# Conv-mixer front end: start-up loads, PE warm-up, activation-table preloads, interleaving of tensor work and layer-norm statistics

A Trainium2 kernel in raw Bass, reviewed for correctness before it was run.

## The reference

~~~python
import jax, jax.numpy as jnp
from jax import lax
import numpy as np
D_MODEL = 1024
BATCH = 1
SEQ = 512
DEPTH = 2
N_MIXERS = 2
CONV_CH = D_MODEL
CONV_KERNEL = 31
GMLP_CHUNK = 128
GMLP_GROUPS = 8
GMLP_DFF = 2 * D_MODEL
GMLP_HALF = GMLP_DFF // 2
GMLP_GROUP_CH = GMLP_HALF // GMLP_GROUPS
FFN_HIDDEN = 2816
FFN_CONV = 3
DEEPNORM_ALPHA = (2.0 * DEPTH) ** 0.25
DEEPNORM_BETA = (8.0 * DEPTH) ** -0.25
LN_EPS = 1e-5
N_CONV_LAYERS = (DEPTH + 1) // 2
N_GMLP_LAYERS = DEPTH // 2
kernel_name = "hybrid_conformer_gmlp_deepnorm"
def layer_norm(x, g, b):
    xf = x.astype(jnp.float32)
    mu = jnp.mean(xf, axis=-1, keepdims=True)
    xc = xf - mu
    var = jnp.mean(xc * xc, axis=-1, keepdims=True)
    y = xc * lax.rsqrt(var + LN_EPS)
    return (y * g.astype(jnp.float32) + b.astype(jnp.float32)).astype(x.dtype)
def causal_depthwise_conv(x, w, b):
    k, c = w.shape
    y = lax.conv_general_dilated(
        x, w[:, None, :].astype(x.dtype), window_strides=(1,), padding=[(k - 1, 0)],
        dimension_numbers=("NWC", "WIO", "NWC"), feature_group_count=c)
    return y + b
def conformer_conv_module(x, w_in, b_in, w_dw, b_dw, ln_g, ln_b, w_out, b_out):
    h = x @ w_in + b_in
    a, gate = jnp.split(h, 2, axis=-1)
    h = a * jax.nn.sigmoid(gate)
    h = causal_depthwise_conv(h, w_dw, b_dw)
    h = jax.nn.silu(layer_norm(h, ln_g, ln_b))
    return h @ w_out + b_out
def chunked_spatial_gating(x, w_in, b_in, ln_g, ln_b, w_s, b_s, w_out, b_out):
    bsz, t, _ = x.shape
    z = jax.nn.gelu(x @ w_in + b_in, approximate=False)
    u, v = jnp.split(z, 2, axis=-1)
    v = layer_norm(v, ln_g, ln_b)
    n_chunks = t // GMLP_CHUNK
    v = v.reshape(bsz, n_chunks, GMLP_CHUNK, GMLP_GROUPS, GMLP_GROUP_CH)
    mask = jnp.tril(jnp.ones((GMLP_CHUNK, GMLP_CHUNK), dtype=bool))
    w_causal = jnp.where(mask[None], w_s, jnp.zeros((), w_s.dtype))
    s = jnp.einsum("gts,bnsgc->bntgc", w_causal, v) + b_s.T[:, :, None]
    s = s.reshape(bsz, t, GMLP_HALF)
    return (u * s) @ w_out + b_out
def conv_ffn(x, w_up, b_up, w_dw, b_dw, w_down, b_down):
    h = x @ w_up + b_up
    h = causal_depthwise_conv(h, w_dw, b_dw)
    g, val = jnp.split(h, 2, axis=-1)
    return (jax.nn.silu(g) * val) @ w_down + b_down
def setup_inputs(seed: int = 0) -> dict:
    key = jax.random.key(seed)
    ks = iter(jax.random.split(key, 32))
    def nrm(shape, std):
        return jax.random.normal(next(ks), shape, jnp.float32) * std
    def xavier_out(shape):
        fan_in, fan_out = shape[-2], shape[-1]
        return nrm(shape, DEEPNORM_BETA * (2.0 / (fan_in + fan_out)) ** 0.5)
    na, nb, d = N_CONV_LAYERS, N_GMLP_LAYERS, D_MODEL
    inp = {}
    inp["x"] = nrm((BATCH, SEQ, d), 1.0)
    inp["conv_w_in"] = nrm((na, d, 2 * CONV_CH), d ** -0.5)
    inp["conv_b_in"] = nrm((na, 2 * CONV_CH), 0.02)
    inp["conv_w_dw"] = nrm((na, CONV_KERNEL, CONV_CH), CONV_KERNEL ** -0.5)
    inp["conv_b_dw"] = nrm((na, CONV_CH), 0.02)
    inp["conv_ln_g"] = 1.0 + nrm((na, CONV_CH), 0.05)
    inp["conv_ln_b"] = nrm((na, CONV_CH), 0.02)
    inp["conv_w_out"] = xavier_out((na, CONV_CH, d))
    inp["conv_b_out"] = nrm((na, d), 0.02)
    inp["gmlp_w_in"] = nrm((nb, d, GMLP_DFF), d ** -0.5)
    inp["gmlp_b_in"] = nrm((nb, GMLP_DFF), 0.02)
    inp["gmlp_ln_g"] = 1.0 + nrm((nb, GMLP_HALF), 0.05)
    inp["gmlp_ln_b"] = nrm((nb, GMLP_HALF), 0.02)
    inp["gmlp_w_s"] = nrm((nb, GMLP_GROUPS, GMLP_CHUNK, GMLP_CHUNK), 0.5 * GMLP_CHUNK ** -0.5)
    inp["gmlp_b_s"] = 1.0 + nrm((nb, GMLP_GROUPS, GMLP_CHUNK), 0.1)
    inp["gmlp_w_out"] = xavier_out((nb, GMLP_HALF, d))
    inp["gmlp_b_out"] = nrm((nb, d), 0.02)
    inp["ffn_w_up"] = nrm((DEPTH, d, 2 * FFN_HIDDEN), d ** -0.5)
    inp["ffn_b_up"] = nrm((DEPTH, 2 * FFN_HIDDEN), 0.02)
    inp["ffn_w_dw"] = nrm((DEPTH, FFN_CONV, 2 * FFN_HIDDEN), FFN_CONV ** -0.5)
    inp["ffn_b_dw"] = nrm((DEPTH, 2 * FFN_HIDDEN), 0.02)
    inp["ffn_w_down"] = xavier_out((DEPTH, FFN_HIDDEN, d))
    inp["ffn_b_down"] = nrm((DEPTH, d), 0.02)
    inp["norm1_g"] = 1.0 + nrm((DEPTH, d), 0.05)
    inp["norm1_b"] = nrm((DEPTH, d), 0.02)
    inp["norm2_g"] = 1.0 + nrm((DEPTH, d), 0.05)
    inp["norm2_b"] = nrm((DEPTH, d), 0.02)
    return inp
def reference(x, conv_w_in, conv_b_in, conv_w_dw, conv_b_dw, conv_ln_g, conv_ln_b,
              conv_w_out, conv_b_out, gmlp_w_in, gmlp_b_in, gmlp_ln_g, gmlp_ln_b,
              gmlp_w_s, gmlp_b_s, gmlp_w_out, gmlp_b_out, ffn_w_up, ffn_b_up,
              ffn_w_dw, ffn_b_dw, ffn_w_down, ffn_b_down, norm1_g, norm1_b,
              norm2_g, norm2_b):
    for i in range(DEPTH):
        j = i // N_MIXERS
        if i % N_MIXERS == 0:
            y = conformer_conv_module(x, conv_w_in[j], conv_b_in[j], conv_w_dw[j], conv_b_dw[j],
                                      conv_ln_g[j], conv_ln_b[j], conv_w_out[j], conv_b_out[j])
        else:
            y = chunked_spatial_gating(x, gmlp_w_in[j], gmlp_b_in[j], gmlp_ln_g[j], gmlp_ln_b[j],
                                       gmlp_w_s[j], gmlp_b_s[j], gmlp_w_out[j], gmlp_b_out[j])
        x = layer_norm(DEEPNORM_ALPHA * x + y, norm1_g[i], norm1_b[i])
        y = conv_ffn(x, ffn_w_up[i], ffn_b_up[i], ffn_w_dw[i], ffn_b_dw[i],
                     ffn_w_down[i], ffn_b_down[i])
        x = layer_norm(DEEPNORM_ALPHA * x + y, norm2_g[i], norm2_b[i])
    return x
_drawn_inputs = setup_inputs
def setup_inputs(seed=0):
    import zlib
    import numpy as np
    out = dict(_drawn_inputs(seed))
    spreads = {}
    factors = {'conv_b_in': 8.0,
     'conv_b_dw': 6.127,
     'conv_ln_g': 4.127,
     'conv_ln_b': 8.0,
     'conv_b_out': 4.019,
     'gmlp_b_in': 8.0,
     'gmlp_ln_g': 8.0,
     'gmlp_ln_b': 42.643,
     'gmlp_b_out': 4.05,
     'ffn_b_up': 5.427,
     'ffn_b_dw': 5.555,
     'ffn_b_down': 2.798,
     'gmlp_b_s': 2.877}
    for name, (base, spread) in spreads.items():
        noise = np.random.default_rng([zlib.crc32(name.encode()), seed]).standard_normal(out[name].shape)
        drawn = base * np.exp(spread * noise) if base else spread * noise
        out[name] = __import__('jax').numpy.asarray(drawn.astype(out[name].dtype))
    for name, factor in factors.items():
        out[name] = (out[name] * factor).astype(out[name].dtype)
    return out
~~~

## The kernel before

This version passed the check below.

Parts that the change does not touch are left out, as marked.

~~~python
import concourse.bass as bass
from concourse import mybir
P = 128
D = 1024
SEQ = 512
DEPTH = 2
NT = SEQ // P
KD = D // P
HID = 2816
KH = HID // P
HALF = 512
TAPS = 31
PAD = TAPS - 1
FTAPS = 3
FPAD = FTAPS - 1
GROUPS = 8
ALPHA = (2.0 * DEPTH) ** 0.25
EPS = 1e-5
UNIT = 1024
U_CONV_IN = 0
U_CONV_OUT = U_CONV_IN + 2 * KD
U_UP0 = U_CONV_OUT + KD
U_DOWN0 = U_UP0 + 2 * KH
U_GV = U_DOWN0 + KH
U_GU = U_GV + KD
U_GOUT = U_GU + KD
U_UP1 = U_GOUT + KD
U_DOWN1 = U_UP1 + 2 * KH
UNITS = U_DOWN1 + KH
RAW = 4
RING = 4
LEAD = 3
LAST = 4
EARLY = (U_UP0, U_GV, U_UP1)
IS_EARLY = [any(e <= u < e + RING for e in EARLY) for u in range(UNITS)]
IN_RING = [u for u in range(UNITS) if not IS_EARLY[u]]
PE_TAPS = [11] * (KD - 1) + [16]
DV_TAPS = [TAPS - n for n in PE_TAPS]
C_CIN_B = 0
C_CDW_W = C_CIN_B + 2 * KD
C_CDW_B = C_CDW_W + KD * TAPS
C_CLN_G = C_CDW_B + KD
C_CLN_B = C_CLN_G + KD
C_GU_B = C_CLN_B + KD
C_FUP_B = C_GU_B + KD
C_FDW_W = C_FUP_B + DEPTH * KH * 2
C_FDW_B = C_FDW_W + DEPTH * KH * 2 * FTAPS
NPAR = C_FDW_B + DEPTH * KH * 2
(R_N1G, R_N1B, R_N2G, R_N2B, R_N3G, R_N3B, R_N4G, R_N4B, R_BO1, R_BO2, R_BO3, R_BO4,
 R_GVB, R_GLG, R_GLB, R_GBS, NROW) = range(17)
def build_trunk(nc, x_tm_d, x_fm_d, weights_d, params_d, rows_d, spatial_d, out_d):
    f32 = mybir.dt.float32
    f32r = mybir.dt.float32r
    ALU = mybir.AluOpType
    ACT = mybir.ActivationFunctionType
    base = (nc.sbuf_base + 63) // 64 * 64
    at = [base]
    def place(name, shape, dt, offset=None):
        size = 4
        for n in shape[1:]:
            size *= n
        if offset is None:
            offset = at[0]
            at[0] += (size + 31) // 32 * 32
        return nc.alloc_sbuf_tensor_at(name, shape, dt, offset=offset)
    raw = place("raw", [P, RAW, UNIT], f32)
    wh = place("wh", [P, RING, UNIT], f32r)
    wl = place("wl", [P, RING, UNIT], f32r)
    xh = place("xh", [P, KD, SEQ], f32r)
    xl = place("xl", [P, KD, SEQ], f32r)
    res = place("res", [P, NT, D], f32)
    par = place("par", [P, NPAR], f32)
    brow = place("brow", [P, D], f32)
    ident = place("ident", [P, P], f32)
    half_m = place("half_m", [P, NT], f32)
    stats = place("stats", [P, NT, 3, 6], f32)
    mv = place("mv", [P, NT, 2], f32)
    veps = place("veps", [P, NT], f32)
    rstd = place("rstd", [P, NT], f32)
    sums = place("sums", [P, NT, 2], f32)
    negm = place("negm", [P, NT], f32)
    sqs = place("sqs", [P, NT], f32)
    s0 = at[0]
    at[0] += 2 * 2080 + 4 * 2048
    grow = place("grow", [P, D], f32, s0)
    brow_n = place("brow_n", [P, D], f32, s0 + 4096)
    bsrow = place("bsrow", [P, GROUPS, P], f32, s0 + 8192)
    gpad = place("gpad", [P, FPAD + SEQ], f32, s0)
    vpad = place("vpad", [P, FPAD + SEQ], f32, s0 + 2080)
    gacc = place("gacc", [P, SEQ], f32, s0 + 4160)
    vacc = place("vacc", [P, SEQ], f32, s0 + 4160 + 2048)
    prod = place("prod", [P, SEQ], f32, s0 + 4160 + 4096)
    h0 = at[0]
    hh = place("hh", [P, KH, SEQ], f32r)
    hl = place("hl", [P, KH, SEQ], f32r)
    assert at[0] <= nc.sbuf_usable_end, (at[0], nc.sbuf_usable_end)
    hend = at[0]
    at[0] = h0
    CW = PAD + SEQ
    xraw = place("xraw", [P, KD, SEQ], f32)
    glu = place("glu", [P, 2, CW], f32)
    gluh = place("gluh", [P, 2, CW], f32r)
    glul = place("glul", [P, 2, CW], f32r)
    sig = place("sig", [P, SEQ], f32)
    acc = place("acc", [P, 2, SEQ], f32)
    cbuf = place("cbuf", [P, 2, SEQ], f32)
    dwl = place("dwl", [P, KD * TAPS], f32)
    dwh = place("dwh", [P, KD * TAPS], f32r)
    diagh = [place(f"diagh{b}", [P, PE_TAPS[KD - 2 + b], P], f32r) for b in range(2)]
    diagl = [place(f"diagl{b}", [P, PE_TAPS[KD - 2 + b], P], f32r) for b in range(2)]
    ctm = place("ctm", [P, NT, D], f32)
    slb = place("slb", [P, 2, SEQ], f32)
    assert at[0] <= hend
    eh = place("eh", [P, RING, UNIT], f32r, h0 + 4096)
    el = place("el", [P, RING, UNIT], f32r, h0 + 49152)
    scaled = place("scaled", [P, D], f32, h0)
    squares = place("squares", [P, D], f32, h0 + 20480)
    wsraw = place("wsraw", [P, GROUPS, P], f32, h0)
    vh = place("vh", [P, NT, D], f32r, h0 + 4096)
    uu = place("uu", [P, KD, SEQ], f32, h0 + 20480)
    gvrow = place("gvrow", [P, D], f32, h0 + 36864)
    glg = place("glg", [P, D], f32, h0 + 36864 + 4096)
    glb = place("glb", [P, D], f32, h0 + 36864 + 8192)
    vl = place("vl", [P, NT, D], f32r, h0 + 49152)
    vtm = place("vtm", [P, NT, D], f32, h0 + 65536)
    wsh = place("wsh", [P, GROUPS, P], f32r, h0 + 81920)
    wsl = place("wsl", [P, GROUPS, P], f32r, h0 + 81920 + 4096)
    ps = nc.alloc_psum_tensor("ps", [P, 8, 512], f32)
    sem = nc.alloc_semaphore
    raw_in = [sem(f"raw_in{i}") for i in range(RAW)]
    xfm_in = [sem(f"xfm_in{i}") for i in range(KD)]
    xtm_in = sem("xtm_in")
    par_in = sem("par_in")
    bo_in = sem("bo_in")
    norm_in = sem("norm_in")
    gv_in = sem("gv_in")
    gm_in = sem("gm_in")
    out_done = sem("out_done")
    const_ok = sem("const_ok")
    w_hi = sem("w_hi")
    w_lo = sem("w_lo")
# ... lines 142 to 155 left out
    conv_c = sem("conv_c")
    ct_pe = sem("ct_pe")
    ct_ok = sem("ct_ok")
    zc = sem("zc")
    zt = sem("zt")
    sl = sem("sl")
# ... lines 162 to 174 left out
    PAD_TAPS = 2 * 2 * FTAPS
# ... lines 176 to 189 left out
    sp_b = sem("sp_b")
    us_s = sem("us_s")
    us_hi = sem("us_hi")
    us_lo = sem("us_lo")
    blk_of = [0, NT - 1, 3 * (NT - 1), 4 * (NT - 1)]
    X0 = KD
    XC = X0 + KD
    XN = [XC + 2 * NT * (n + 1) for n in range(3)]
    B0 = [0, 0, 4, 4]
    B1 = [4, 4, 0, 0]
    def split_at(u):
        if IS_EARLY[u]:
            q = (u - max(e for e in EARLY if e <= u)) % RING
            return eh[:, q, :], el[:, q, :]
        q = IN_RING.index(u) % RING
        return wh[:, q, :], wl[:, q, :]
    def wait_split(eng, u):
        if u == U_UP0:
            eng.wait_ge(w_used, U_CONV_OUT + 4)
        elif u == U_GV:
            eng.wait_ge(w_used, U_GV - LAST)
        elif u == U_UP1:
            eng.wait_ge(sp, GROUPS)
        elif not IS_EARLY[u] and IN_RING.index(u) >= RING:
            eng.wait_ge(w_used, IN_RING[IN_RING.index(u) - RING] + 1)
    block = nc.Block()
    block.__enter__()
    @block.sync
    def _(eng):
        def load(slot, unit):
            eng.dma_start(raw[:, slot, :], weights_d[bass.ds(unit, 1), :, :].rearrange("o p n -> p (o n)")
                          ).then_inc(raw_in[slot], 16)
        load(0, 0)
        load(1, 1)
        eng.dma_start(par[:, :], params_d).then_inc(par_in, 16)
        load(2, 2)
        load(3, 3)
        eng.wait_ge(x_lo, KD)
        eng.dma_start(brow[:, :], rows_d[R_BO1:R_BO1 + 1, :].partition_broadcast(P)).then_inc(bo_in, 16)
        for t in range(NT):
            eng.dma_start(res[:, t, :], x_tm_d[t * P:(t + 1) * P, :]).then_inc(xtm_in, 16)
        eng.dma_start(grow[:, :], rows_d[R_N1G:R_N1G + 1, :].partition_broadcast(P)).then_inc(norm_in, 16)
        eng.dma_start(brow_n[:, :], rows_d[R_N1B:R_N1B + 1, :].partition_broadcast(P)).then_inc(norm_in, 16)
        with eng.Fori(1, UNITS // RAW) as i:
            for s in range(RAW):
                eng.wait_ge(w_lo, i * RAW + (s - RAW + 1))
                load(s, i * RAW + s)
        for t in range(NT):
            eng.wait_ge(x_ok, 3 * NT + t + 1)
            eng.dma_start(out_d[t * P:(t + 1) * P, :], res[:, t, :]).then_inc(out_done, 16)
        eng.wait_ge(out_done, 16 * NT)
    @block.gpsimd
    def _(eng):
        def root(k, t, n):
            eng.wait_ge(eps_ok, k + 1)
            eng.tensor_tensor(rstd[:, t:t + n], veps[:, t:t + n], half_m[:, t:t + n], ALU.pow).then_inc(rstd_ok, 1)
        def mixer_root(k, seen, t, n):
            eng.wait_ge(var_ok, seen)
            eng.tensor_scalar(veps[:, t:t + n], mv[:, t:t + n, 1], EPS, None, ALU.add).then_inc(eps_ok, 1)
            root(k, t, n)
        def norm_root(k, seen, t):
            eng.wait_ge(sq_ok, seen)
            eng.tensor_scalar(veps[:, t:t + 1], sqs[:, t:t + 1], 1.0 / D, EPS, ALU.mult, ALU.add).then_inc(eps_ok, 1)
            root(k, t, 1)
        eng.memset(half_m[:, :], -0.5).then_inc(const_ok, 1)
        eng.memset(ident[:, :], 0.0).then_inc(const_ok, 1)
        eng.wait_ge(const_ok, 2)
        eng.affine_select(out=ident[:, :], in_=ident[:, :], compare_op=ALU.not_equal, fill=1.0, base=0,
                          pattern=[[-1, P]], channel_multiplier=1).then_inc(const_ok, 1)
        eng.wait_ge(xtm_in, 16 * NT)
        eng.wait_ge(bo_in, 16)
        for t in range(NT):
            eng.tensor_scalar(res[:, t, :], res[:, t, :], ALPHA, None, ALU.mult).then_inc(res_mul, 1)
            eng.wait_ge(res_mul, t + 1)
            eng.tensor_tensor(res[:, t, :], res[:, t, :], brow[:, :], ALU.add).then_inc(res0_ok, 1)
        mixer_root(0, 1, 0, NT)
        for n in range(2):
            for t in range(NT):
                norm_root(1 + n * NT + t, n * NT + t + 1, t)
        eng.wait_ge(gm_in, 16 * 4)
        eng.affine_select(out=wsraw[:, :, :], in_=wsraw[:, :, :], compare_op=ALU.is_ge, fill=0.0,
                          base=0, pattern=[[0, GROUPS], [1, P]], channel_multiplier=-1).then_inc(ws_m, 1)
        for t in range(NT):
            mixer_root(1 + 2 * NT + t, t + 2, t, 1)
        for n in range(2, 4):
            for t in range(NT):
                norm_root(1 + (n + 1) * NT + t, n * NT + t + 1, t)
    @block.scalar
    def _(eng):
        def his(units):
            for u in units:
                if u < UNITS:
                    wait_split(eng, u)
                    eng.wait_ge(raw_in[u % RAW], 16 + u // RAW * 16)
                    eng.activation(split_at(u)[0], raw[:, u % RAW, :], ACT.Copy).then_inc(w_hi, 1)
        def row(dst, r, s):
            eng.dma_start(dst, rows_d[r:r + 1, :].partition_broadcast(P)).then_inc(s, 16)
        def norm_rows(n):
            row(grow[:, :], R_N1G + 2 * n, norm_in)
            row(brow_n[:, :], R_N1B + 2 * n, norm_in)
        for k in range(KD):
            eng.dma_start(xraw[:, k, :], x_fm_d[:, k, :]).then_inc(xfm_in[k], 16)
        for k in range(KD):
            eng.wait_ge(xfm_in[k], 16)
            eng.activation(xh[:, k, :], xraw[:, k, :], ACT.Copy).then_inc(x_hi, 1)
            if k == 0:
                his([0])
        his(range(1, LEAD))
        eng.wait_ge(par_in, 16)
        eng.wait_ge(const_ok, 3)
        def diagonals(j):
            if j == 0:
                eng.wait_ge(dw_ok, 2)
            if j >= 2:
                eng.wait_ge(dw_pe, j - 1)
            for q in range(PE_TAPS[j]):
                c = j * TAPS + DV_TAPS[j] + q
                eng.activation(diagh[j % 2][:, q, :], ident[:, :], ACT.Copy, scale=par[:, C_CDW_W + c:C_CDW_W + c + 1])
                last = eng.activation(diagl[j % 2][:, q, :], ident[:, :], ACT.Copy, scale=dwl[:, c:c + 1])
            last.then_inc(diag, 1)
        def ct_out(j):
            eng.wait_ge(ct_pe, j + 1)
            eng.activation(ctm[:, :, j * P:(j + 1) * P],
                           ps[:, 6 + j % 2, :].rearrange("p (t n) -> p t n", t=NT), ACT.Copy).then_inc(ct_ok, 1)
        diagonals(0)
        for j in range(KD):
            his([2 * j + LEAD])
            eng.wait_ge(w_used, 2 * j + 1)
            if j >= 1:
                eng.wait_ge(glu_s, j)
            b = C_CIN_B + KD + j
            eng.activation(sig[:, :], ps[:, 2 * j % 4, :], ACT.Sigmoid, bias=par[:, b:b + 1]).then_inc(gate_s, 1)
            eng.wait_ge(glu_s, j + 1)
            if j >= 2:
                eng.wait_ge(dw_pe, j - 1)
            eng.activation(gluh[:, j % 2, PAD:CW], glu[:, j % 2, PAD:CW], ACT.Copy).then_inc(glu_hi, 1)
            his([2 * j + 1 + LEAD])
            if j >= 2:
                ct_out(j - 2)
            if j + 1 < KD:
                diagonals(j + 1)
        eng.wait_ge(res0_ok, NT)
        row(brow[:, :], R_BO2, bo_in)
        ct_out(KD - 2)
        ct_out(KD - 1)
        ahead = {0: U_CONV_OUT + 3, 3: U_CONV_OUT + 4, 5: U_CONV_OUT + 5, 7: U_CONV_OUT + 6}
        for k in range(KD):
            eng.wait_ge(zt, k + 1)
            if k >= 2:
                eng.wait_ge(x_lo, X0 + k - 1)
            eng.activation(slb[:, k % 2, :], ps[:, 4 + k % 2, :], ACT.Silu, scale=par[:, C_CLN_G + k:C_CLN_G + k + 1],
                           bias=par[:, C_CLN_B + k:C_CLN_B + k + 1]).then_inc(sl, 1)
            eng.wait_ge(sl, k + 1)
            eng.activation(xh[:, k, :], slb[:, k % 2, :], ACT.Copy).then_inc(x_hi, 1)
            if k in ahead:
                his([ahead[k]])
        his([U_CONV_OUT + 7])
        his(range(U_UP0, U_UP0 + RING))
        def squared(n, t):
            eng.wait_ge(mean_ok, n * NT + t + 1)
            eng.activation(squares[:, :], res[:, t, :], ACT.Square, bias=negm[:, t:t + 1],
                           accum_out=sqs[:, t:t + 1]).then_inc(sq_ok, 1)
        def block_hi(n, t):
            for q in range(2):
                eng.wait_ge(xt, 2 * (n * NT + t) + q + 1)
                eng.activation(xh[:, 4 * q:4 * q + 4, t * P:(t + 1) * P],
                               ps[:, B0[n] + 2 * (t % 2) + q, :].rearrange("p (k n) -> p k n", k=4), ACT.Copy).then_inc(x_hi, 1)
        def norm(n):
            for t in range(NT - 1):
                squared(n, t)
            if n < 3:
                for t in range(NT - 1):
                    block_hi(n, t)
            squared(n, NT - 1)
            if n < 3:
                block_hi(n, NT - 1)
        def ffn_up(layer, u0, bank0):
            first_tap = PAD_TAPS * (layer + 1) + 6 * KH * layer
            slot0 = IN_RING.index(u0 + RING) % RING
            def tile(i, q, ahead):
# ... lines 370 to 372 left out
                for v, (buf, signal) in enumerate(((gpad, g_in), (vpad, v_in))):
                    eng.wait_ge(w_used, i * 4 + (u0 + 2 * q + v + 1))
                    eng.wait_ge(tap, i * 12 + (done - 3 + 3 * v))
                    c = pair * 2 + (C_FUP_B + 2 * KH * layer + v)
                    eng.activation(buf[:, FPAD:], ps[:, bank0 + 2 * q + v, :], ACT.Identity,
                                   bias=par[:, bass.ds(c, 1)]).then_inc(signal, 1)
                    if v == 0:
                        ahead(2 * q + 1)
                eng.wait_ge(tap, i * 12 + (done + 3))
                eng.activation(gacc[:, :], gacc[:, :], ACT.Silu).then_inc(gs, 1)
                eng.wait_ge(pr, pair + (layer * KH + 1))
                eng.activation(hh[:, bass.ds(pair, 1), :].rearrange("p o n -> p (o n)"), prod[:, :], ACT.Copy).then_inc(h_hi, 1)
            for q in range(2):
                tile(0, q, lambda c: his([u0 + c + LEAD] if c else []))
            with eng.Fori(1, KH // 2) as i:
                def ahead(c):
# ... lines 389 to 399 left out
        norm_rows(1)
        his(range(U_DOWN0 + LEAD, U_GV + RING))
        norm(1)
        eng.wait_ge(w_used, U_GV)
# ... lines 404 to 410 left out
        for h in range(2):
            for t in range(NT):
                eng.wait_ge(v_ev, h * NT + t + 1)
                eng.activation(vtm[:, t, h * HALF:(h + 1) * HALF], vtm[:, t, h * HALF:(h + 1) * HALF], ACT.Gelu).then_inc(v_gelu, 1)
                if h == 0:
                    his([U_GV + 4 + t])
            if h == 0:
                his(range(U_GU, U_GU + LEAD))
        his([U_GU + LEAD])
        eng.wait_ge(ws_m, 1)
        eng.activation(wsh[:, :, :], wsraw[:, :, :], ACT.Copy).then_inc(ws_hi, 1)
        for j in range(KD):
            eng.wait_ge(w_used, U_GU + j + 1)
            eng.activation(uu[:, j, :], ps[:, 4 + j % 4, :], ACT.Gelu, bias=par[:, C_GU_B + j:C_GU_B + j + 1]).then_inc(u_gelu, 1)
            his([U_GU + 4 + j])
            if j < NT:
                eng.wait_ge(v_n, j + 1)
                eng.activation(vh[:, j, :], vtm[:, j, :], ACT.Copy).then_inc(v_hi, 1)
        eng.wait_ge(res_ok, 2 * NT)
        row(brow[:, :], R_BO4, bo_in)
        for g in range(GROUPS):
            eng.wait_ge(us_s, g + 1)
            if g == 0:
                eng.wait_ge(w_used, U_GU + KD)
            eng.activation(xh[:, g, :], uu[:, g, :], ACT.Copy).then_inc(us_hi, 1)
            if g % 2 and g >= 3:
                his([U_GOUT + 4 + (g - 3) // 2])
        his([U_GOUT + 7])
        his(range(U_UP1, U_UP1 + RING))
        norm(2)
        ffn_up(1, U_UP1, 0)
        eng.wait_ge(h_lo, 2 * KH)
        norm_rows(3)
        his(range(U_DOWN1 + LEAD, UNITS))
        norm(3)
    @block.vector
    def _(eng):
        def los(units):
            for u in units:
                if u < UNITS:
                    wait_split(eng, u)
                    eng.wait_ge(w_hi, u + 1)
                    h, l = split_at(u)
                    eng.tensor_tensor(l, raw[:, u % RAW, :], h.bitcast(f32), ALU.subtract).then_inc(w_lo, 1)
        seq = [0]
        def stat(ins):
            seq[0] += 1
            ins.then_inc(st_ok, 1)
            return seq[0]
        eng.memset(glu[:, :, 0:PAD], 0.0).then_inc(dw_ok, 1)
        eng.memset(gluh[:, :, 0:PAD].bitcast(f32), 0.0)
        eng.memset(glul[:, :, 0:PAD].bitcast(f32), 0.0)
        for k in range(KD):
            eng.wait_ge(x_hi, k + 1)
            eng.tensor_tensor(xl[:, k, :], xraw[:, k, :], xh[:, k, :].bitcast(f32), ALU.subtract).then_inc(x_lo, 1)
            if k == 0:
                los([0])
        los([1])
        eng.wait_ge(par_in, 16)
        n = stat(eng.tensor_copy(dwh[:, :], par[:, C_CDW_W:C_CDW_W + KD * TAPS]))
        eng.wait_ge(st_ok, n)
        eng.tensor_tensor(dwl[:, :], par[:, C_CDW_W:C_CDW_W + KD * TAPS], dwh[:, :].bitcast(f32), ALU.subtract).then_inc(dw_ok, 1)
        los([2])
        taps_before = 0
        for j in range(KD):
            los([2 * j + LEAD])
            eng.wait_ge(gate_s, j + 1)
            eng.wait_ge(w_used, 2 * j + 2)
            eng.scalar_tensor_tensor(out=glu[:, j % 2, PAD:CW], in0=ps[:, (2 * j + 1) % 4, :], scalar=par[:, C_CIN_B + j:C_CIN_B + j + 1],
                                     in1=sig[:, :], op0=ALU.add, op1=ALU.mult).then_inc(glu_s, 1)
            los([2 * j + 1 + LEAD])
            eng.wait_ge(glu_hi, j + 1)
            eng.tensor_tensor(glul[:, j % 2, PAD:CW], glu[:, j % 2, PAD:CW], gluh[:, j % 2, PAD:CW].bitcast(f32),
                              ALU.subtract).then_inc(glu_lo, 1)
            for k in range(DV_TAPS[j]):
                c = C_CDW_W + j * TAPS + k
                if k == 0:
                    eng.tensor_scalar(acc[:, 0, :], glu[:, j % 2, 0:SEQ], par[:, c:c + 1],
                                      par[:, C_CDW_B + j:C_CDW_B + j + 1], ALU.mult, ALU.add).then_inc(dw_tap, 1)
                elif k == 1:
                    eng.tensor_scalar(acc[:, 1, :], glu[:, j % 2, 1:1 + SEQ], par[:, c:c + 1], None, ALU.mult).then_inc(dw_tap, 1)
                else:
                    eng.wait_ge(dw_tap, taps_before + k - 1)
                    eng.scalar_tensor_tensor(out=acc[:, k % 2, :], in0=glu[:, j % 2, k:k + SEQ], scalar=par[:, c:c + 1],
                                             in1=acc[:, k % 2, :], op0=ALU.mult, op1=ALU.add).then_inc(dw_tap, 1)
            taps_before += DV_TAPS[j]
            eng.wait_ge(dw_tap, taps_before)
            n = stat(eng.tensor_tensor(acc[:, 0, :], acc[:, 0, :], acc[:, 1, :], ALU.add))
            eng.wait_ge(st_ok, n)
            eng.wait_ge(dw_pe, j + 1)
            if j >= 2:
                eng.wait_ge(ct_pe, j - 1)
            eng.tensor_tensor(cbuf[:, j % 2, :], acc[:, 0, :], ps[:, 4 + j % 2, :], ALU.add).then_inc(conv_c, 1)
            if j == 6:
                eng.wait_ge(ct_ok, 4)
                for t in range(NT):
                    stat(eng.bn_stats(stats[:, t, 0, :], ctm[:, t, 0:HALF]))
        eng.wait_ge(ct_ok, KD - 1)
        for t in range(NT):
            stat(eng.bn_stats(stats[:, t, 1, :], ctm[:, t, HALF:D - P]))
        eng.wait_ge(ct_ok, KD)
        for t in range(NT):
            n = stat(eng.bn_stats(stats[:, t, 2, :], ctm[:, t, D - P:D]))
        eng.wait_ge(st_ok, n)
        for t in range(NT):
            ins = eng.bn_aggr(mv[:, t, :], stats[:, t, :, :].rearrange("p a b -> p (a b)"))
        ins.then_inc(var_ok, 1)
        eng.wait_ge(var_ok, 1)
        eng.wait_ge(rstd_ok, 1)
        for h in range(2):
            for t in range(NT):
                c = ctm[:, t, h * HALF:(h + 1) * HALF]
                eng.tensor_scalar(c, c, mv[:, t, 0:1], rstd[:, t:t + 1], ALU.subtract, ALU.mult).then_inc(zc, 1)
        ahead = {0: U_CONV_OUT + 3, 3: U_CONV_OUT + 4, 5: U_CONV_OUT + 5, 7: U_CONV_OUT + 6}
        for k in range(KD):
            eng.wait_ge(x_hi, X0 + k + 1)
            eng.tensor_tensor(xl[:, k, :], slb[:, k % 2, :], xh[:, k, :].bitcast(f32), ALU.subtract).then_inc(x_lo, 1)
            if k in ahead:
                los([ahead[k]])
        los([U_CONV_OUT + 7])
        def half_sum(n, t, h):
            r = res[:, t, h * HALF:(h + 1) * HALF]
            bank = (B1 if h else B0)[n] + t
            return stat(eng.scalar_tensor_tensor(out=r, in0=ps[:, bank, :], scalar=1.0, in1=r, op0=ALU.mult, op1=ALU.add,
                                                 accum_out=sums[:, t, h:h + 1]))
        def first_halves(n, u_half):
            eng.wait_ge(w_used, u_half)
            if n == 0:
                eng.wait_ge(res0_ok, NT)
            for t in range(NT):
                half_sum(n, t, 0)
        def second_half(n, t, u_end):
            if t < NT - 1:
                eng.wait_ge(blk, blk_of[n] + t + 1)
            else:
                eng.wait_ge(w_used, u_end)
            eng.wait_ge(st_ok, half_sum(n, t, 1))
            eng.tensor_scalar(negm[:, t:t + 1], sums[:, t, 0:1], sums[:, t, 1:2], -1.0 / D, ALU.add, ALU.mult).then_inc(mean_ok, 1)
            if t == 0:
                eng.wait_ge(norm_in, 32 * (n + 1))
            eng.wait_ge(mean_ok, n * NT + t + 1)
            eng.scalar_tensor_tensor(out=scaled[:, :], in0=res[:, t, :], scalar=negm[:, t:t + 1], in1=grow[:, :],
                                     op0=ALU.add, op1=ALU.mult).then_inc(nrm, 1)
            eng.wait_ge(nrm, n * NT + t + 1)
            eng.wait_ge(rstd_ok, 1 + n * NT + t + 1 + (NT if n >= 2 else 0))
            eng.scalar_tensor_tensor(out=res[:, t, :], in0=scaled[:, :], scalar=rstd[:, t:t + 1], in1=brow_n[:, :],
                                     op0=ALU.mult, op1=ALU.add).then_inc(x_ok, 1)
        def block_lo(n, t):
            for q in range(2):
                eng.wait_ge(x_hi, XC + n * 2 * NT + 2 * t + q + 1)
                eng.tensor_tensor(xl[:, 4 * q:4 * q + 4, t * P:(t + 1) * P],
                                  ps[:, B0[n] + 2 * (t % 2) + q, :].rearrange("p (k n) -> p k n", k=4),
                                  xh[:, 4 * q:4 * q + 4, t * P:(t + 1) * P].bitcast(f32), ALU.subtract).then_inc(x_lo, 1)
        def norm(n, u_end):
# ... lines 565 to 577 left out
        def ffn_up(layer, u0):
# ... lines 579 to 608 left out
            for q in range(2):
                tile(0, q, lambda c: los([u0 + c + LEAD] if c else []))
            residual(2 * layer + 1)
            with eng.Fori(1, KH // 2) as i:
# ... lines 613 to 618 left out
        def ffn_down(n, u0):
            los(range(u0 + LEAD, u0 + KH // 2 + RING))
            first_halves(n, u0 + KH // 2)
            los(range(u0 + KH // 2 + RING, u0 + KH + (RING if n < 3 else 0)))
            norm(n, u0 + KH)
        first_halves(0, U_CONV_OUT + 4)
        los(range(U_UP0, U_UP0 + RING))
        norm(0, U_UP0)
        ffn_up(0, U_UP0)
        ffn_down(1, U_DOWN0)
        eng.wait_ge(gv_in, 16)
        for h in range(2):
            for t in range(NT):
                if h == 0 and t < NT - 1:
                    eng.wait_ge(blk, 2 * (NT - 1) + t + 1)
                else:
                    eng.wait_ge(w_used, U_GV + 4 * (h + 1))
                cols = slice(h * HALF, (h + 1) * HALF)
                eng.tensor_tensor(vtm[:, t, cols], ps[:, 4 - 4 * h + t, :], gvrow[:, cols], ALU.add).then_inc(v_ev, 1)
                if h == 0:
                    los([U_GV + 4 + t])
                if t >= 1:
                    eng.wait_ge(v_gelu, h * NT + t)
                    stat(eng.bn_stats(stats[:, t - 1, h, :], vtm[:, t - 1, cols]))
            eng.wait_ge(v_gelu, (h + 1) * NT)
            n = stat(eng.bn_stats(stats[:, NT - 1, h, :], vtm[:, NT - 1, cols]))
            if h == 0:
                los([U_GU])
                residual(2)
                los([U_GU + 1, U_GU + 2])
        los([U_GU + LEAD])
        eng.wait_ge(st_ok, n)
        for t in range(NT):
            eng.bn_aggr(mv[:, t, :], stats[:, t, 0:2, :].rearrange("p a b -> p (a b)")).then_inc(var_ok, 1)
        eng.wait_ge(gm_in, 16 * 4)
        for t in range(NT):
            eng.wait_ge(var_ok, t + 2)
            k = stat(eng.scalar_tensor_tensor(out=vtm[:, t, :], in0=vtm[:, t, :], scalar=mv[:, t, 0:1], in1=glg[:, :],
                                              op0=ALU.subtract, op1=ALU.mult))
            eng.wait_ge(st_ok, k)
            eng.wait_ge(rstd_ok, 1 + 2 * NT + t + 1)
            eng.scalar_tensor_tensor(out=vtm[:, t, :], in0=vtm[:, t, :], scalar=rstd[:, t:t + 1], in1=glb[:, :],
                                     op0=ALU.mult, op1=ALU.add).then_inc(v_n, 1)
            los([U_GU + 4 + t])
            eng.wait_ge(v_hi, t + 1)
            eng.tensor_tensor(vl[:, t, :], vtm[:, t, :], vh[:, t, :].bitcast(f32), ALU.subtract).then_inc(v_lo, 1)
# ... lines 665 to 667 left out
        def gated(g):
            eng.wait_ge(sp, g + 1)
            bias = bsrow[:, g:g + 1, :].broadcast_to([P, NT, P])
            s_g = ps[:, g % 4, :].rearrange("p (n t) -> p n t", n=NT)
            eng.tensor_tensor(s_g, s_g, bias, ALU.add).then_inc(sp_b, 1)
            eng.wait_ge(sp_b, g + 1)
            eng.wait_ge(u_gelu, g + 1)
            eng.tensor_tensor(uu[:, g, :], ps[:, g % 4, :], uu[:, g, :], ALU.mult).then_inc(us_s, 1)
        los(range(U_GU + 8, U_GU + 10))
        gated(0)
        gated(1)
        los(range(U_GU + 10, U_GU + 12))
        for g in range(GROUPS):
            if g >= 2:
# ... lines 682 to 684 left out
            if g % 2 and g >= 3:
                los([U_GOUT + 4 + (g - 3) // 2])
        los([U_GOUT + 7])
        first_halves(2, U_GOUT + 4)
        los(range(U_UP1, U_UP1 + RING))
        norm(2, U_UP1)
        ffn_up(1, U_UP1)
        ffn_down(3, U_DOWN1)
    @block.tensor
    def _(eng):
        def up(w, bank, cols=slice(0, SEQ), before=None):
            w_h, w_l = w
            for k in range(KD):
                if before is not None:
                    before(k)
                a, b = w_h[:, k * P:(k + 1) * P], w_l[:, k * P:(k + 1) * P]
                eng.matmul(ps[:, bank, cols], a, xh[:, k, cols], start=(k == 0), stop=False)
                eng.matmul(ps[:, bank, cols], a, xl[:, k, cols], start=False, stop=False)
                mm = eng.matmul(ps[:, bank, cols], b, xh[:, k, cols], start=False, stop=(k == KD - 1))
            return mm
        def down(u, c, t, bank, st_h, st_l, k, first, last):
            h, l = split_at(u)
            w_h, w_l = h[:, c * HALF:(c + 1) * HALF], l[:, c * HALF:(c + 1) * HALF]
            s_h, s_l = st_h[:, k, t * P:(t + 1) * P], st_l[:, k, t * P:(t + 1) * P]
            eng.matmul(ps[:, bank + t, :], s_h, w_h, start=first, stop=False)
            eng.matmul(ps[:, bank + t, :], s_h, w_l, start=False, stop=False)
            return eng.matmul(ps[:, bank + t, :], s_l, w_h, start=False, stop=last)
        def down_by_k(u0, n, bank, st_h, st_l, k0, kn, before=None):
            for i in range(n):
# ... lines 714 to 721 left out
        def down_by_block(u0, n, bank, st_h, st_l, k0, kn, after, before=None):
            for t in range(NT):
# ... lines 724 to 731 left out
                    if t == NT - 1:
                        mm.then_inc(w_used, 1)
                if t < NT - 1:
                    mm.then_inc(blk, 1)
                after(t)
        def unit_conv(u):
            j = u // 2
            eng.wait_ge(w_lo, u + 1)
            if j >= 2:
                eng.wait_ge(glu_s if u % 2 else gate_s, j - 1)
            def before(k):
                if u == 0:
                    eng.wait_ge(x_lo, k + 1)
            up(split_at(u), u % 4, before=before).then_inc(w_used, 1)
        def taps(j):
            eng.wait_ge(glu_lo, j + 1)
            eng.wait_ge(diag, j + 1)
            if j >= 2:
                eng.wait_ge(conv_c, j - 1)
            b, n = j % 2, PE_TAPS[j]
            for q in range(n):
                k = DV_TAPS[j] + q
                eng.matmul(ps[:, 4 + b, :], diagh[b][:, q, :], gluh[:, b, k:k + SEQ], start=(q == 0), stop=False)
                eng.matmul(ps[:, 4 + b, :], diagh[b][:, q, :], glul[:, b, k:k + SEQ], start=False, stop=False)
                mm = eng.matmul(ps[:, 4 + b, :], diagl[b][:, q, :], gluh[:, b, k:k + SEQ], start=False, stop=(q == n - 1))
            mm.then_inc(dw_pe, 1)
        def to_tm(j):
            eng.wait_ge(conv_c, j + 1)
            if j >= 2:
                eng.wait_ge(ct_ok, j - 1)
            for t in range(NT):
                mm = eng.transpose(ps[:, 6 + j % 2, t * P:(t + 1) * P], cbuf[:, j % 2, t * P:(t + 1) * P], ident[:, :])
            mm.then_inc(ct_pe, 1)
        for j in range(KD + 2):
            if j < KD:
                unit_conv(2 * j)
                unit_conv(2 * j + 1)
            if 1 <= j <= KD:
                taps(j - 1)
            if j >= 2:
                to_tm(j - 2)
        def to_fm(k):
            if k % 4 == 0:
                eng.wait_ge(zc, NT * (k // 4 + 1))
            if k >= 2:
                eng.wait_ge(sl, k - 1)
            for t in range(NT):
                mm = eng.transpose(ps[:, 4 + k % 2, t * P:(t + 1) * P], ctm[:, t, k * P:(k + 1) * P], ident[:, :])
            mm.then_inc(zt, 1)
        def conv_tile(k):
            if k == 0:
                to_fm(0)
                to_fm(1)
            elif k + 1 < KD:
                to_fm(k + 1)
            eng.wait_ge(x_lo, X0 + k + 1)
        def block_fm(n, t):
            eng.wait_ge(x_ok, n * NT + t + 1)
            for q in range(2):
                if t >= 2:
                    eng.wait_ge(x_lo, XC + n * 2 * NT + 2 * (t - 2) + q + 1)
                elif t == 0 and q == 0:
                    eng.wait_ge(mean_ok, n * NT + 1)
                for k in range(4):
                    mm = eng.transpose(ps[:, B0[n] + 2 * (t % 2) + q, k * P:(k + 1) * P],
                                       res[:, t, (4 * q + k) * P:(4 * q + k + 1) * P], ident[:, :])
                mm.then_inc(xt, 1)
        def after(n):
            def f(t):
                if t == 2 and n < 3:
                    block_fm(n, 0)
                    block_fm(n, 1)
                if t == 3 and n < 3:
                    block_fm(n, 2)
            return f
        def wait_x(n, t):
            eng.wait_ge(x_lo, XC + n * 2 * NT + 2 * (t + 1))
# ... lines 809 to 839 left out
        def spatial(g):
# ... lines 841 to 845 left out
            for n in range(NT):
                o = ps[:, g % 4, n * P:(n + 1) * P]
                a, b = vh[:, n, g * P:(g + 1) * P], vl[:, n, g * P:(g + 1) * P]
                eng.matmul(o, a, wsh[:, g, :], start=True, stop=False)
# ... lines 850 to 872 left out
def kernel(**inputs):
# ... lines 874 to 879 left out
    def down_units(w):
        return w.reshape(-1, 2, P, 2, HALF).transpose(3, 0, 2, 1, 4).reshape(-1, P, UNIT)
    def interleaved(first, second):
        return np.stack([up_units(first), up_units(second)], 1).reshape(-1, P, UNIT)
# ... lines 884 to 893 left out
    def pairs(v):
        v = v.reshape(DEPTH, -1, 2, KH, P)
        return v.transpose(4, 0, 3, 2, 1).reshape(P, -1)
    dw = a["conv_w_dw"][0].reshape(TAPS, KD, P).transpose(2, 1, 0).reshape(P, -1)
    params = np.ascontiguousarray(np.concatenate([
        columns(a["conv_b_in"][0]), dw, columns(a["conv_b_dw"][0]), columns(a["conv_ln_g"][0]),
# ... lines 900 to 916 left out
    args = [nc.dram_tensor(k, v.shape, mybir.dt.from_np(v.dtype), kind="ExternalInput").ap() for k, v in arrays.items()]
    out = nc.dram_tensor("d_out", (SEQ, D), mybir.dt.float32, kind="ExternalOutput").ap()
# ... lines 919 to 922 left out
~~~

## The change

The change shortens the conformer conv phase. The feature-major input loads move to the sync queue, the Sigmoid and Silu tables are preloaded with tiny activations, and the PE is kept busy with dummy transposes until the first weights arrive. On the PE, the transposes and depthwise taps run between the two unit matmuls of each step, and one more tap of the last channel block moves to the PE. The layer-norm statistics start earlier, with the last block read straight from PSUM, and normalisation proceeds in quarters so that the transposes back can begin sooner.

~~~diff
--- before.py
+++ after.py
@@ -29,13 +29,14 @@
 UNITS = U_DOWN1 + KH
 RAW = 4
 RING = 4
 LEAD = 3
+WARM = 20
 LAST = 4
 EARLY = (U_UP0, U_GV, U_UP1)
 IS_EARLY = [any(e <= u < e + RING for e in EARLY) for u in range(UNITS)]
 IN_RING = [u for u in range(UNITS) if not IS_EARLY[u]]
-PE_TAPS = [11] * (KD - 1) + [16]
+PE_TAPS = [11] * (KD - 1) + [17]
 DV_TAPS = [TAPS - n for n in PE_TAPS]
 C_CIN_B = 0
 C_CDW_W = C_CIN_B + 2 * KD
 C_CDW_B = C_CDW_W + KD * TAPS
@@ -72,8 +73,9 @@
     par = place("par", [P, NPAR], f32)
     brow = place("brow", [P, D], f32)
     ident = place("ident", [P, P], f32)
     half_m = place("half_m", [P, NT], f32)
+    spare = place("spare", [P, NT], f32)
     stats = place("stats", [P, NT, 3, 6], f32)
     mv = place("mv", [P, NT, 2], f32)
     veps = place("veps", [P, NT], f32)
     rstd = place("rstd", [P, NT], f32)
@@ -101,12 +103,13 @@
     glu = place("glu", [P, 2, CW], f32)
     gluh = place("gluh", [P, 2, CW], f32r)
     glul = place("glul", [P, 2, CW], f32r)
     sig = place("sig", [P, SEQ], f32)
+    a0 = at[0]
     acc = place("acc", [P, 2, SEQ], f32)
+    dwh = place("dwh", [P, KD * TAPS], f32r, a0)
     cbuf = place("cbuf", [P, 2, SEQ], f32)
     dwl = place("dwl", [P, KD * TAPS], f32)
-    dwh = place("dwh", [P, KD * TAPS], f32r)
     diagh = [place(f"diagh{b}", [P, PE_TAPS[KD - 2 + b], P], f32r) for b in range(2)]
     diagl = [place(f"diagl{b}", [P, PE_TAPS[KD - 2 + b], P], f32r) for b in range(2)]
     ctm = place("ctm", [P, NT, D], f32)
     slb = place("slb", [P, 2, SEQ], f32)
@@ -219,8 +222,10 @@
         def load(slot, unit):
             eng.dma_start(raw[:, slot, :], weights_d[bass.ds(unit, 1), :, :].rearrange("o p n -> p (o n)")
                           ).then_inc(raw_in[slot], 16)
         load(0, 0)
+        for k in range(KD):
+            eng.dma_start(xraw[:, k, :], x_fm_d[:, k, :]).then_inc(xfm_in[k], 16)
         load(1, 1)
         eng.dma_start(par[:, :], params_d).then_inc(par_in, 16)
         load(2, 2)
         load(3, 3)
@@ -283,18 +288,19 @@
                     eng.wait_ge(raw_in[u % RAW], 16 + u // RAW * 16)
                     eng.activation(split_at(u)[0], raw[:, u % RAW, :], ACT.Copy).then_inc(w_hi, 1)
         def row(dst, r, s):
             eng.dma_start(dst, rows_d[r:r + 1, :].partition_broadcast(P)).then_inc(s, 16)
+        def table_of(func):
+            eng.activation(spare[:, :], half_m[:, :], func)
+        eng.wait_ge(const_ok, 1)
         def norm_rows(n):
             row(grow[:, :], R_N1G + 2 * n, norm_in)
             row(brow_n[:, :], R_N1B + 2 * n, norm_in)
-        for k in range(KD):
-            eng.dma_start(xraw[:, k, :], x_fm_d[:, k, :]).then_inc(xfm_in[k], 16)
+        table_of(ACT.Sigmoid)
+        his([0])
         for k in range(KD):
             eng.wait_ge(xfm_in[k], 16)
             eng.activation(xh[:, k, :], xraw[:, k, :], ACT.Copy).then_inc(x_hi, 1)
-            if k == 0:
-                his([0])
         his(range(1, LEAD))
         eng.wait_ge(par_in, 16)
         eng.wait_ge(const_ok, 3)
         def diagonals(j):
@@ -330,8 +336,9 @@
                 diagonals(j + 1)
         eng.wait_ge(res0_ok, NT)
         row(brow[:, :], R_BO2, bo_in)
         ct_out(KD - 2)
+        table_of(ACT.Silu)
         ct_out(KD - 1)
         ahead = {0: U_CONV_OUT + 3, 3: U_CONV_OUT + 4, 5: U_CONV_OUT + 5, 7: U_CONV_OUT + 6}
         for k in range(KD):
             eng.wait_ge(zt, k + 1)
@@ -459,13 +466,12 @@
             return seq[0]
         eng.memset(glu[:, :, 0:PAD], 0.0).then_inc(dw_ok, 1)
         eng.memset(gluh[:, :, 0:PAD].bitcast(f32), 0.0)
         eng.memset(glul[:, :, 0:PAD].bitcast(f32), 0.0)
+        los([0])
         for k in range(KD):
             eng.wait_ge(x_hi, k + 1)
             eng.tensor_tensor(xl[:, k, :], xraw[:, k, :], xh[:, k, :].bitcast(f32), ALU.subtract).then_inc(x_lo, 1)
-            if k == 0:
-                los([0])
         los([1])
         eng.wait_ge(par_in, 16)
         n = stat(eng.tensor_copy(dwh[:, :], par[:, C_CDW_W:C_CDW_W + KD * TAPS]))
         eng.wait_ge(st_ok, n)
@@ -493,34 +499,36 @@
                     eng.wait_ge(dw_tap, taps_before + k - 1)
                     eng.scalar_tensor_tensor(out=acc[:, k % 2, :], in0=glu[:, j % 2, k:k + SEQ], scalar=par[:, c:c + 1],
                                              in1=acc[:, k % 2, :], op0=ALU.mult, op1=ALU.add).then_inc(dw_tap, 1)
             taps_before += DV_TAPS[j]
+            if j in (5, 6):
+                eng.wait_ge(ct_ok, 4)
+                for t in (2 * j - 10, 2 * j - 9):
+                    stat(eng.bn_stats(stats[:, t, 0, :], ctm[:, t, 0:HALF]))
+            if j == KD - 1:
+                eng.wait_ge(ct_ok, KD - 1)
+                for t in range(NT):
+                    stat(eng.bn_stats(stats[:, t, 1, :], ctm[:, t, HALF:D - P]))
             eng.wait_ge(dw_tap, taps_before)
             n = stat(eng.tensor_tensor(acc[:, 0, :], acc[:, 0, :], acc[:, 1, :], ALU.add))
             eng.wait_ge(st_ok, n)
             eng.wait_ge(dw_pe, j + 1)
             if j >= 2:
                 eng.wait_ge(ct_pe, j - 1)
             eng.tensor_tensor(cbuf[:, j % 2, :], acc[:, 0, :], ps[:, 4 + j % 2, :], ALU.add).then_inc(conv_c, 1)
-            if j == 6:
-                eng.wait_ge(ct_ok, 4)
-                for t in range(NT):
-                    stat(eng.bn_stats(stats[:, t, 0, :], ctm[:, t, 0:HALF]))
-        eng.wait_ge(ct_ok, KD - 1)
+        eng.wait_ge(ct_pe, KD)
         for t in range(NT):
-            stat(eng.bn_stats(stats[:, t, 1, :], ctm[:, t, HALF:D - P]))
-        eng.wait_ge(ct_ok, KD)
-        for t in range(NT):
-            n = stat(eng.bn_stats(stats[:, t, 2, :], ctm[:, t, D - P:D]))
+            n = stat(eng.bn_stats(stats[:, t, 2, :], ps[:, 6 + (KD - 1) % 2, t * P:(t + 1) * P]))
         eng.wait_ge(st_ok, n)
         for t in range(NT):
             ins = eng.bn_aggr(mv[:, t, :], stats[:, t, :, :].rearrange("p a b -> p (a b)"))
         ins.then_inc(var_ok, 1)
         eng.wait_ge(var_ok, 1)
         eng.wait_ge(rstd_ok, 1)
-        for h in range(2):
+        eng.wait_ge(ct_ok, KD)
+        for h in range(4):
             for t in range(NT):
-                c = ctm[:, t, h * HALF:(h + 1) * HALF]
+                c = ctm[:, t, 2 * h * P:2 * (h + 1) * P]
                 eng.tensor_scalar(c, c, mv[:, t, 0:1], rstd[:, t:t + 1], ALU.subtract, ALU.mult).then_inc(zc, 1)
         ahead = {0: U_CONV_OUT + 3, 3: U_CONV_OUT + 4, 5: U_CONV_OUT + 5, 7: U_CONV_OUT + 6}
         for k in range(KD):
             eng.wait_ge(x_hi, X0 + k + 1)
@@ -761,19 +769,23 @@
                 eng.wait_ge(ct_ok, j - 1)
             for t in range(NT):
                 mm = eng.transpose(ps[:, 6 + j % 2, t * P:(t + 1) * P], cbuf[:, j % 2, t * P:(t + 1) * P], ident[:, :])
             mm.then_inc(ct_pe, 1)
+        eng.wait_ge(const_ok, 3)
+        for _ in range(WARM):
+            eng.transpose(ps[:, 7, 0:P], ident[:, :], ident[:, :])
         for j in range(KD + 2):
             if j < KD:
                 unit_conv(2 * j)
-                unit_conv(2 * j + 1)
+            if j >= 2:
+                to_tm(j - 2)
             if 1 <= j <= KD:
                 taps(j - 1)
-            if j >= 2:
-                to_tm(j - 2)
+            if j < KD:
+                unit_conv(2 * j + 1)
         def to_fm(k):
-            if k % 4 == 0:
-                eng.wait_ge(zc, NT * (k // 4 + 1))
+            if k % 2 == 0:
+                eng.wait_ge(zc, NT * (k // 2 + 1))
             if k >= 2:
                 eng.wait_ge(sl, k - 1)
             for t in range(NT):
                 mm = eng.transpose(ps[:, 4 + k % 2, t * P:(t + 1) * P], ctm[:, t, k * P:(k + 1) * P], ident[:, :])
~~~

## The check

The check is the build for the chip, then a run in the instruction-level simulator with its race detector on. The run must end, and the outputs must be finite and agree with the reference within bounds. The ways it can end:

A. it passes
B. a data race: two accesses to the same memory (SBUF, PSUM or DRAM) that nothing orders, a PSUM bank conflict among them
C. a semaphore race: a wait that different increments can meet, or an increment or clear that is not ordered with a wait and can change what the wait sees
D. deadlock or hang: instructions wait on each other for ever, whether the build finds the cycle, the simulator stops, or the run times out
E. NaN or inf turns up in an output or on the way
F. wrong values: finite, but they differ from the reference by more than the check allows
G. a read of memory that was never written or still holds another tile's data, or an access out of bounds
H. the build refuses the kernel: no space, an operand or instruction that the hardware rules do not allow, or a check of the builder such as low-precision accumulation
I. the chip stops the program with an error

## The review, before the run

**Bank 7 at the end of the conv loop (least trusted).** The last `to_tm(7)` writes `ps[:, 6 + 7 % 2, :]`, which is bank 7, and raises `ct_pe` to 8.
- ScalarE runs `ct_out(KD - 1)`. It waits `ct_pe >= 8` and reads all of bank 7 into `ctm`.
- VectorE now runs `eng.wait_ge(ct_pe, KD)` and then four `bn_stats(stats[:, t, 2, :], ps[:, 6 + (KD - 1) % 2, t * P:(t + 1) * P])`, also on bank 7.
- Both engines wait for the same increment and neither waits for the other. VectorE's `wait_ge(ct_ok, KD)` comes only after `rstd_ok`, behind the four reads.
- Before the change, this block came from `ctm` after `ct_ok >= KD`, so VectorE did not touch bank 7 here.
- By values this is harmless, since both only read. The Trainium skill's page "PSUM — Partial Sum Buffer" says two engines on one bank and quadrant collide even when both only read.
- The overlap is likely in time. ScalarE has finished `ct_out(6)` and the Silu preload during `taps(7)`, and VectorE has just written `cbuf`. Both should be parked on `ct_pe`.
- The rest of the code shown orders such pairs. For example, `block_lo` waits `x_hi` before it reads the bank `block_hi` read.

**PE reorder.** Step j is now `unit_conv(2j)`, `to_tm(j-2)`, `taps(j-1)`, `unit_conv(2j+1)`.
- `taps(j-1)` needs `glu_lo >= j`, which needs `w_used >= 2j`. That was reached in step j-1.
- `diag >= j` comes from ScalarE step j-2, or from the call before the loop for j = 1.
- `to_tm(j-2)` needs `conv_c >= j-1`, which needs `taps(j-2)` from the previous PE step.
- No cycle was found. `w_used` still counts units in order.

**Earlier statistics.**
- At j=5 VectorE waits `ct_ok >= 4`, meaning `ct_out(3)` in ScalarE step 5. Its `to_tm(3)` precedes `unit_conv(11)`, which VectorE already awaited through `w_used >= 12`.
- Tile indices `2j-10, 2j-9` give 0,1 and 2,3.
- At j=7 the wait `ct_ok >= 7` needs `to_tm(6)`, which needs `conv_c >= 7` from j=6. It sits ahead of `taps(7)`, so there is no deadlock.
- ScalarE's intervening `res0_ok` wait depends only on GpSimd, on early loads and on the start-up `x_lo` increments that sync awaits before it issues those loads.

**Quarter normalisation.** `zc` rises 16 times in quarter order. `to_fm` waits 4, 8, 12 and 16 for column pairs 0–1 to 6–7. The in-place writes to `ctm` follow `ct_ok >= KD`. This is safe.

**`dwh` over `acc`.** `dwh` takes 992 bytes of `acc[:, 0, :]`. It is read only to form `dwl`, earlier on VectorE than the first tap write. The `glu_hi` wait ahead of each step's first tap, which the older code already has, follows a later `glu_s` increment of VectorE and so orders that write after the earlier reads.

**Space.** The conv area adds up to 89824 bytes against 90112 for `hh` plus `hl`. `diagh1` and `diagl1` hold 17 slices. `el` ends at h0+65536, below `ctm` at h0+69344. `spare` adds 32 bytes to a total near 208.9 kB before the base, which should fit.

**Tap split.** 14 + 17 = 31. The highest parameter column used is 7*31+14+16 = 247, inside 248.

**Start-up.**
- Each `xfm_in[k]` still gets one DMA increment.
- `his([0])` and `los([0])` move ahead together, so `w_hi` and `w_lo` order holds.
- `const_ok >= 1` is met by the `half_m` memset, the first of the in-order GpSimd increments.
- The warm-up waits `const_ok >= 3`, so `ident` is complete. Its writes to bank 7 are overwritten by `to_tm(1)` on the same engine.

**Numerics.** `bn_stats` on PSUM sees the same fp32 values that were copied to `ctm`, and each instruction has one PSUM input. No change is expected.

The remaining doubt is whether the race detector counts two reads as a bank conflict.

Chances: A 30%, B 60%, C 3%, D 2%, E 1%, F 1%, G 1%, H 1%, I 1%.

Forecast: B.

## The result

The version failed with a data race.

~~~text
PsumBankConflict: PSUM bank conflict (core 0): Activation READ(ps) and the earlier DVE READ(ps) both use PSUM bank 7, partitions 0-31, and nothing orders them: the earlier instruction is DVE instruction #230 and engine Activation is only synchronized with DVE instructions through #226. Two engines may not access one 2048-byte PSUM bank within the same 32-partition quadrant at the same time, reads included and whether or not their bytes overlap (here partitions 0-127 on DVE and 0-127 on Activation): the bank is one single-ported RAM per partition and the hardware does not arbitrate. On trn2 the NEFF runs to completion and NRT reports TRAINIUM_NC_ERROR_TYPE_PSUM_COLLISION (NRT_EXEC_COMPLETED_WITH_ERR, code 1004), a colliding read can return corrupted data and a colliding Activation or DVE write is mostly dropped; measured for every pairing of a PE write, an Activation read or write and a DVE read or write in one block, clean across quadrants and across banks. Order the two with a semaphore wait, or put them on different banks. (neuron-cc's scheduler fences such pairs, in a pass concourse does not run; Tile serializes the accesses to each PSUM bank.)
Prior Instruction I-1799 : DVE BNStats out=[dt.float32@stats_60_set+66:[[72, 128], [1, 6]]] in=[dt.float32@ps_set+3968:[[4096, 128], [1, 128]]]  update:S[st_ok]++1
Current Instruction I-625 : ACT Activation wait:S[ct_pe]>=8 out=[dt.float32@ctm_90_set+896:[[4096, 128], [1024, 4], [1, 128]]] in=[dt.float32@ps_set+3584:[[4096, 128], [1, 512]], 0, 1, 0] func=ActivationFunctionType.Copy  update:S[ct_ok]++1
~~~

## The repair

A later version passed the same check. Against the failing version:

~~~diff
--- before.py
+++ after.py
@@ -153,18 +153,19 @@
     gate_s = sem("gate_s")
     glu_s = sem("glu_s")
     glu_hi = sem("glu_hi")
     glu_lo = sem("glu_lo")
     dw_pe = sem("dw_pe")
     dw_tap = sem("dw_tap")
     conv_c = sem("conv_c")
     ct_pe = sem("ct_pe")
     ct_ok = sem("ct_ok")
+    ct_stat = sem("ct_stat")
     zc = sem("zc")
     zt = sem("zt")
     sl = sem("sl")
     blk = sem("blk")
     st_ok = sem("st_ok")
     var_ok = sem("var_ok")
     mean_ok = sem("mean_ok")
     sq_ok = sem("sq_ok")
     eps_ok = sem("eps_ok")
@@ -332,18 +333,19 @@
             his([2 * j + 1 + LEAD])
             if j >= 2:
                 ct_out(j - 2)
             if j + 1 < KD:
                 diagonals(j + 1)
         eng.wait_ge(res0_ok, NT)
         row(brow[:, :], R_BO2, bo_in)
         ct_out(KD - 2)
         table_of(ACT.Silu)
+        eng.wait_ge(ct_stat, 1)
         ct_out(KD - 1)
         ahead = {0: U_CONV_OUT + 3, 3: U_CONV_OUT + 4, 5: U_CONV_OUT + 5, 7: U_CONV_OUT + 6}
         for k in range(KD):
             eng.wait_ge(zt, k + 1)
             if k >= 2:
                 eng.wait_ge(x_lo, X0 + k - 1)
             eng.activation(slb[:, k % 2, :], ps[:, 4 + k % 2, :], ACT.Silu, scale=par[:, C_CLN_G + k:C_CLN_G + k + 1],
                            bias=par[:, C_CLN_B + k:C_CLN_B + k + 1]).then_inc(sl, 1)
             eng.wait_ge(sl, k + 1)
@@ -511,20 +513,21 @@
             eng.wait_ge(dw_tap, taps_before)
             n = stat(eng.tensor_tensor(acc[:, 0, :], acc[:, 0, :], acc[:, 1, :], ALU.add))
             eng.wait_ge(st_ok, n)
             eng.wait_ge(dw_pe, j + 1)
             if j >= 2:
                 eng.wait_ge(ct_pe, j - 1)
             eng.tensor_tensor(cbuf[:, j % 2, :], acc[:, 0, :], ps[:, 4 + j % 2, :], ALU.add).then_inc(conv_c, 1)
         eng.wait_ge(ct_pe, KD)
         for t in range(NT):
-            n = stat(eng.bn_stats(stats[:, t, 2, :], ps[:, 6 + (KD - 1) % 2, t * P:(t + 1) * P]))
-        eng.wait_ge(st_ok, n)
+            ins = eng.bn_stats(stats[:, t, 2, :], ps[:, 6 + (KD - 1) % 2, t * P:(t + 1) * P])
+        ins.then_inc(ct_stat, 1)
+        eng.wait_ge(ct_stat, 1)
         for t in range(NT):
             ins = eng.bn_aggr(mv[:, t, :], stats[:, t, :, :].rearrange("p a b -> p (a b)"))
         ins.then_inc(var_ok, 1)
         eng.wait_ge(var_ok, 1)
         eng.wait_ge(rstd_ok, 1)
         eng.wait_ge(ct_ok, KD)
         for h in range(4):
             for t in range(NT):
                 c = ctm[:, t, 2 * h * P:2 * (h + 1) * P]
~~~

## Which parts matter

Each of these was run through the same check:

- only the part of the repair at lines 162 to 162 (from `zc = sem("zc")`) of the failing version: failed with a data race, as before
- the repair without its part at lines 341 to 341 (from `ct_out(KD - 1)`) of the failing version: failed with a data race, as before
- the repair without its part at lines 520 to 521 (from `n = stat(eng.bn_stats(stats[:, t, 2, :], ps[:, 6 + (KD - 1) % 2, t * P`) of the failing version: deadlocked ("DeadlockException: Deadlock detected! / simulate(): machine quiescent with 64 timeline(s) still parked — deadlock: /   core 0 I-1809: parked on SemWait { wait: SyncWait { sync_type: semaphore, id: 138, ant_name: Some("ct_ok"), wait_mode: sem_ge_imm, wait_value: Some(8), wait_reg: None }, receive_overhead_ns: 7 }")

## Why

**The fault.** Two engines read the same PSUM bank after the same event, and neither waits for the other.

The last `to_tm(7)` writes `ps[:, 6 + j % 2, t * P:(t + 1) * P]` with j = 7, which is bank 7, and its `ct_pe` increment brings the count to 8. Two readers wait for that count:

- ScalarE, in `ct_out(KD - 1)`, does `eng.wait_ge(ct_pe, j + 1)` and copies the whole bank into `ctm`.
- VectorE does `eng.wait_ge(ct_pe, KD)` and issues four `bn_stats` on `ps[:, 6 + (KD - 1) % 2, t * P:(t + 1) * P]`.

VectorE's `eng.wait_ge(ct_ok, KD)` would order it after the copy, but it stands below the four reads, the `bn_aggr` loop and the `rstd_ok` wait. ScalarE has no wait on any of the four reads. The earlier version read this block from `ctm` after `ct_ok` reached `KD`, so VectorE did not touch the bank here.

**The message fits.** A partition row of `ps` holds 4096 elements and bank 7 starts at 7·512 = 3584. The Activation reads 512 elements from +3584 and writes `ctm` at +896 = 7·128, so it is `ct_out(7)`, and its wait is printed as `S[ct_pe]>=8`. The DVE read at +3968 is 3584 + 3·128, and its output at +66 is 3·18 + 2·6. It is therefore the `bn_stats` of t = 3, the last of the four.

ScalarE's knowledge of VectorE here comes through `to_tm(7)`, which waits for `conv_c` ≥ 8, raised by the `cbuf` add of j = 7. If that add is DVE #226, the four `bn_stats` are #227 to #230, which matches "only synchronized with DVE instructions through #226". This numbering is inferred.

**The repair.** A new semaphore `ct_stat` is raised by the last of the four `bn_stats`, and ScalarE does `eng.wait_ge(ct_stat, 1)` before `ct_out(KD - 1)`. VectorE executes in order, so the increment on the fourth read covers the other three. The copy now starts after all four, which is a real ordering and a cure. The price is that ScalarE's copy can no longer overlap those reads; no timing is shown.

The runs of parts show what is needed:

- The declaration alone leaves the race.
- Without ScalarE's wait, the race remains as before.
- Without VectorE's part, nothing raises `ct_stat`. In code order, ScalarE stops at its `ct_stat` wait, above the copy that would bring `ct_ok` to 8. VectorE passes its four reads and the aggregation and parks at `eng.wait_ge(ct_ok, KD)`, the wait printed for I-1809. ScalarE's own wait is not in the printed excerpt.

In the full repair VectorE raises `ct_stat` above its `ct_ok` wait, so the two waits form no cycle.

Replacing the `st_ok` wait with `eng.wait_ge(ct_stat, 1)` before `bn_aggr` moves that local dependency to the new semaphore. The statistics of the first two column groups are already covered by the `st_ok` wait of j = 7. This replacement is not what removes the race.

The warm-up transposes, the table preloads, the PE reorder, the quarter normalisation, the moved loads and `dwh` over `acc` do not differ between the failing version and the one that passed, so the cure did not need any of them changed, and the message names none of them.

**Not settled.** The message reports a missing order, not how far the two reads overlapped in time. Whether pairs with t = 0, 1 or 2 would also be reported is not shown. Reading the last block from `ctm` after `ct_ok`, as the earlier version did, would take VectorE's read off the bank; in this version it was not run.

## On a chip

Yes, if the two reads overlap, which is possible because both engines are released by the same `ct_pe` increment. The Trainium skill's page "PSUM — Partial Sum Buffer" reports that a ScalarE read and a VectorE read of one bank and quadrant raise `PSUM_COLLISION` (status 1004) and mostly give wrong data, which here could spoil the last block of `ctm` or its statistics. How often this kernel would overlap them on a chip was not run.

## The review in hindsight

The review named the fault and chose B. The deciding step was to set the two waits side by side: "Both engines wait for the same increment and neither waits for the other", and then to note that VectorE's `ct_ok` wait comes "behind the four reads". The tool's message reports that pair, with the Activation wait printed as `S[ct_pe]>=8`.

Treating read against read as a conflict was the other necessary step, since by values the pair is harmless. The review still left 30% on A because of "whether the race detector counts two reads as a bank conflict", and the message answers that with "reads included".

The argument that the two are "likely" to overlap because both "should be parked on `ct_pe`" was not needed. The message rests on the missing order, and no run shows the timing.

The places it cleared (PE reorder, earlier statistics, quarter normalisation, `dwh` over `acc`, tap split, start-up) are unchanged in the version that passed.

## What to carry to other kernels

When a change makes a second engine read a result straight from PSUM rather than from its SBUF copy, list every engine that touches that bank and find a semaphore between each pair, reads against reads included. Two waits on the producer's same increment order each reader after the producer but say nothing about the readers between themselves. When one reader is made to wait for the other, put the increment on the first reader's last read of the bank, and make sure it stands above any wait by the first reader on work that the second does after its new wait.
